# A change to a kernel

A Trainium2 kernel in Tile. Each change is traced through the code before it is run; then its result is given, and at the end why.

## The reference

~~~python
import math
import jax, jax.numpy as jnp
from jax import lax
import numpy as np
D_MODEL = 1024
BATCH = 1
SEQ = 1024
DEPTH = 2
N_MIXERS = 2
N_GLA = (DEPTH + 1) // 2
N_DIFF = DEPTH // 2
GLA_HEADS = 4
GLA_DK = D_MODEL // 2
GLA_DV = D_MODEL
GLA_HK = GLA_DK // GLA_HEADS
GLA_HV = GLA_DV // GLA_HEADS
GLA_GATE_RANK = 16
GLA_TAU = 16.0
GLA_CHUNK = 64
DIFF_HEADS = 8
DIFF_HEAD_DIM = D_MODEL // (2 * DIFF_HEADS)
Q_BLOCK = 128
D_FF = -(-8 * D_MODEL // (3 * 256)) * 256
NORM_EPS = 1e-6
SUBLN_EPS = 1e-5
kernel_name = "hybrid_gla_diffattn_swiglu"
def rmsnorm(x, g, eps=NORM_EPS):
    xf = x.astype(jnp.float32)
    y = xf * lax.rsqrt(jnp.mean(xf * xf, axis=-1, keepdims=True) + eps)
    return (y * g.astype(jnp.float32)).astype(x.dtype)
def gla_mixer(h, w_in, w_gate_a, w_gate_b, b_gate, g_norm, w_out):
    B, S, _ = h.shape
    H, HK, HV, C = GLA_HEADS, GLA_HK, GLA_HV, GLA_CHUNK
    N = S // C
    proj = h @ w_in
    q, k, v, r = jnp.split(proj, [GLA_DK, 2 * GLA_DK, 2 * GLA_DK + GLA_DV], axis=-1)
    gk = jax.nn.log_sigmoid(((h @ w_gate_a) @ w_gate_b + b_gate).astype(jnp.float32)) / GLA_TAU
    def to_chunks(t, d):
        return t.reshape(B, N, C, H, d).transpose(1, 0, 3, 2, 4).astype(jnp.float32)
    qc = to_chunks(q, HK) * (HK ** -0.5)
    kc = to_chunks(k, HK)
    vc = to_chunks(v, HV)
    gc = to_chunks(gk, HK)
    causal = jnp.tril(jnp.ones((C, C), dtype=bool))
    def step(state, inp):
        qi, ki, vi, gi = inp
        b = jnp.cumsum(gi, axis=-2)
        o_inter = jnp.einsum('bhck,bhkv->bhcv', qi * jnp.exp(b), state)
        rel = b[:, :, :, None, :] - b[:, :, None, :, :]
        rel = jnp.where(causal[:, :, None], rel, -jnp.inf)
        attn = jnp.einsum('bhik,bhjk,bhijk->bhij', qi, ki, jnp.exp(rel))
        o = o_inter + jnp.einsum('bhij,bhjv->bhiv', attn, vi)
        b_last = b[:, :, -1:, :]
        new_state = (jnp.exp(b_last[:, :, 0, :, None]) * state
                     + jnp.einsum('bhck,bhcv->bhkv', ki * jnp.exp(b_last - b), vi))
        return new_state, o
    state0 = jnp.zeros((B, H, HK, HV), jnp.float32)
    _, o = lax.scan(step, state0, (qc, kc, vc, gc))
    o = o.transpose(1, 0, 3, 2, 4).reshape(B, S, H, HV)
    o = rmsnorm(o, g_norm).astype(h.dtype)
    o = o.reshape(B, S, GLA_DV) * jax.nn.silu(r)
    return o @ w_out
def diff_mixer(h, w_in, lam_q1, lam_k1, lam_q2, lam_k2, g_norm, w_out, lambda_init):
    B, S, _ = h.shape
    H, d = DIFF_HEADS, DIFF_HEAD_DIM
    proj = h @ w_in
    q, k, v = jnp.split(proj, 3, axis=-1)
    q = q.reshape(B, S, H, 2, d).transpose(0, 2, 3, 1, 4)
    k = k.reshape(B, S, H, 2, d).transpose(0, 2, 3, 1, 4)
    v = v.reshape(B, S, H, 2 * d).transpose(0, 2, 1, 3)
    lam = (jnp.exp(jnp.sum(lam_q1.astype(jnp.float32) * lam_k1.astype(jnp.float32)))
           - jnp.exp(jnp.sum(lam_q2.astype(jnp.float32) * lam_k2.astype(jnp.float32)))
           + lambda_init)
    scale = d ** -0.5
    outs = []
    for blk in range(S // Q_BLOCK):
        q0, kend = blk * Q_BLOCK, (blk + 1) * Q_BLOCK
        qb = q[:, :, :, q0:kend]
        kb = k[:, :, :, :kend]
        vb = v[:, :, :kend]
        s = jnp.einsum('bhcqd,bhckd->bhcqk', qb, kb).astype(jnp.float32) * scale
        qpos = q0 + jnp.arange(Q_BLOCK)
        kpos = jnp.arange(kend)
        s = jnp.where(kpos[None, :] <= qpos[:, None], s, -jnp.inf)
        p = jax.nn.softmax(s, axis=-1)
        a = p[:, :, 0] - lam * p[:, :, 1]
        outs.append(jnp.einsum('bhqk,bhkv->bhqv', a.astype(vb.dtype), vb))
    o = jnp.concatenate(outs, axis=2)
    o = rmsnorm(o, g_norm, SUBLN_EPS) * (1.0 - lambda_init)
    o = o.astype(h.dtype).transpose(0, 2, 1, 3).reshape(B, S, H * 2 * d)
    return o @ w_out
def swiglu(h, w_in, w_out):
    gate, up = jnp.split(h @ w_in, 2, axis=-1)
    return (jax.nn.silu(gate) * up) @ w_out
def setup_inputs(seed: int = 0) -> dict:
    key = jax.random.key(seed)
    ks = jax.random.split(key, 20)
    D = D_MODEL
    def w(k, shape, fan_in):
        return jax.random.normal(k, shape, jnp.float32) * fan_in ** -0.5
    def gain(k, shape):
        return 1.0 + 0.02 * jax.random.normal(k, shape, jnp.float32)
    gla_in_w = 2 * GLA_DK + 2 * GLA_DV
    return {
        "x": jax.random.normal(ks[0], (BATCH, SEQ, D), jnp.float32),
        "gla_w_in": w(ks[1], (N_GLA, D, gla_in_w), D),
        "gla_w_gate_a": w(ks[2], (N_GLA, D, GLA_GATE_RANK), D),
        "gla_w_gate_b": w(ks[3], (N_GLA, GLA_GATE_RANK, GLA_DK), GLA_GATE_RANK),
        "gla_b_gate": 0.1 * jax.random.normal(ks[4], (N_GLA, GLA_DK), jnp.float32),
        "gla_norm": gain(ks[5], (N_GLA, GLA_HV)),
        "gla_w_out": w(ks[6], (N_GLA, GLA_DV, D), GLA_DV),
        "diff_w_in": w(ks[7], (N_DIFF, D, 3 * D), D),
        "diff_lam_q1": 0.1 * jax.random.normal(ks[8], (N_DIFF, DIFF_HEAD_DIM), jnp.float32),
        "diff_lam_k1": 0.1 * jax.random.normal(ks[9], (N_DIFF, DIFF_HEAD_DIM), jnp.float32),
        "diff_lam_q2": 0.1 * jax.random.normal(ks[10], (N_DIFF, DIFF_HEAD_DIM), jnp.float32),
        "diff_lam_k2": 0.1 * jax.random.normal(ks[11], (N_DIFF, DIFF_HEAD_DIM), jnp.float32),
        "diff_norm": gain(ks[12], (N_DIFF, 2 * DIFF_HEAD_DIM)),
        "diff_w_out": w(ks[13], (N_DIFF, D, D), D),
        "norm_mixer": gain(ks[14], (DEPTH, D)),
        "norm_ffn": gain(ks[15], (DEPTH, D)),
        "ffn_w_in": w(ks[16], (DEPTH, D, 2 * D_FF), D),
        "ffn_w_out": w(ks[17], (DEPTH, D_FF, D), D_FF),
        "norm_final": gain(ks[18], (D,)),
    }
def reference(x, gla_w_in, gla_w_gate_a, gla_w_gate_b, gla_b_gate, gla_norm, gla_w_out,
              diff_w_in, diff_lam_q1, diff_lam_k1, diff_lam_q2, diff_lam_k2, diff_norm,
              diff_w_out, norm_mixer, norm_ffn, ffn_w_in, ffn_w_out, norm_final):
    for i in range(DEPTH):
        h = rmsnorm(x, norm_mixer[i])
        j = i // N_MIXERS
        if i % N_MIXERS == 0:
            y = gla_mixer(h, gla_w_in[j], gla_w_gate_a[j], gla_w_gate_b[j], gla_b_gate[j],
                          gla_norm[j], gla_w_out[j])
        else:
            lambda_init = 0.8 - 0.6 * math.exp(-0.3 * i)
            y = diff_mixer(h, diff_w_in[j], diff_lam_q1[j], diff_lam_k1[j], diff_lam_q2[j],
                           diff_lam_k2[j], diff_norm[j], diff_w_out[j], lambda_init)
        x = x + y
        x = x + swiglu(rmsnorm(x, norm_ffn[i]), ffn_w_in[i], ffn_w_out[i])
    return rmsnorm(x, norm_final)
_drawn_inputs = setup_inputs
def setup_inputs(seed=0):
    import zlib
    import numpy as np
    out = dict(_drawn_inputs(seed))
    spreads = {}
    factors = {'gla_norm': 3.797,
     'diff_lam_k1': 8.0,
     'diff_lam_q2': 8.0,
     'diff_norm': 6.419,
     'norm_ffn': 2.761,
     'norm_final': 2.902}
    for name, (base, spread) in spreads.items():
        noise = np.random.default_rng([zlib.crc32(name.encode()), seed]).standard_normal(out[name].shape)
        drawn = base * np.exp(spread * noise) if base else spread * noise
        out[name] = __import__('jax').numpy.asarray(drawn.astype(out[name].dtype))
    for name, factor in factors.items():
        out[name] = (out[name] * factor).astype(out[name].dtype)
    return out
~~~

## The kernel

This version passes the check below. Parts that the changes do not touch are left out, as marked.

~~~python
import math
from contextlib import ExitStack
import concourse.bass as bass
import concourse.tile as tile
from concourse import mybir
from concourse._compat import with_exitstack
F32 = mybir.dt.float32
F32R = mybir.dt.float32r
BF16 = mybir.dt.bfloat16
U8 = mybir.dt.uint8
AF = mybir.ActivationFunctionType
ALU = mybir.AluOpType
AX = mybir.AxisListType
P = 128
S = 1024
D = 1024
KD = D // P
NH = 2
HT = S // NH
GH = 4
CPH = HT // P
DH = 8
DFT = 22
LEVELS = (64, 32, 16, 8, 4, 2, 1)
LAMBDA_INIT = 0.8 - 0.6 * math.exp(-0.3 * 1)
def merge(main, filler):
    if not main:
        return list(filler)
    out, done = [], 0
    n, k = len(main), len(filler)
    for i, f in enumerate(main):
        out.append(f)
        upto = (i + 1) * k // n
        out.extend(filler[done:upto])
        done = upto
    return out
def emit(steps):
    for f in steps:
        f()
@with_exitstack
def trunk_kernel(ctx: ExitStack, tc: tile.TileContext, xT, gin, gv, ga, gb, gout,
                 din, dv, dout, fin, fout, vecs, lamv, outT):
    nc = tc.nc
    mm = nc.tensor.matmul
    const = ctx.enter_context(tc.tile_pool(name="const", bufs=1))
    xpool = ctx.enter_context(tc.tile_pool(name="xpool", bufs=1))
    hpool = ctx.enter_context(tc.tile_pool(name="hpool", bufs=1))
    wpool = ctx.enter_context(tc.tile_pool(name="wpool", bufs=4))
    tmp = ctx.enter_context(tc.tile_pool(name="tmp", bufs=2))
    ident = const.tile([P, P], F32, name="ident")
    identb = const.tile([P, P], BF16, name="identb")
    ones = const.tile([P, P], F32, name="ones")
    cmask = const.tile([P, P], BF16, name="cmask")
    vec = const.tile([P, 48], F32, name="vec")
    neglam = const.tile([P, 1], F32, name="neglam")
    gdiff = const.tile([P, 1], F32, name="gdiff")
    eps6 = const.tile([P, 1], F32, name="eps6")
    eps5 = const.tile([P, 1], F32, name="eps5")
    xt = [[xpool.tile([P, HT], F32, name=f"x{k}_{s}") for s in range(NH)] for k in range(KD)]
    for s in range(NH):
        for k in range(KD):
            nc.sync.dma_start(out=xt[k][s], in_=xT[k * P:(k + 1) * P, s * HT:(s + 1) * HT])
    nc.scalar.dma_start(out=vec, in_=vecs)
    nc.vector.memset(ones, 1.0)
    nc.vector.memset(eps6, 1e-6)
# ... lines 66 to 72 left out
    dots = const.tile([P, 2], F32, name="dots")
    def lam_consts():
        lamb = tmp.tile([P, HT], F32, name="sq", bufs=2)[:, :256].rearrange("p (a b) -> p a b", a=4)
        nc.scalar.dma_start(out=lamb, in_=lamv.partition_broadcast(P))
        pr = tmp.tile([P, HT], F32, name="sq", bufs=2)[:, :128].rearrange("p (a b) -> p a b", a=2)
        for i in range(2):
            nc.vector.tensor_tensor(out=pr[:, i, :], in0=lamb[:, 2 * i, :], in1=lamb[:, 2 * i + 1, :], op=ALU.mult)
        nc.vector.reduce_sum(out=dots, in_=pr, axis=AX.X)
        nc.scalar.activation(out=dots, in_=dots, func=AF.Exp)
        nc.vector.tensor_tensor(out=neglam, in0=dots[:, 1:2], in1=dots[:, 0:1], op=ALU.subtract)
        nc.vector.tensor_scalar(out=neglam, in0=neglam, scalar1=-LAMBDA_INIT, scalar2=None, op0=ALU.add)
        nc.vector.tensor_scalar(out=gdiff, in0=vec[:, 42:43], scalar1=1.0 - LAMBDA_INIT, scalar2=None,
                                op0=ALU.mult)
    def load_w(src, pool=None):
        raw = wpool.tile([P, 1024], F32, name="wraw", bufs=2)
        pool = pool or wpool
        hi = pool.tile([P, 1024], F32R, name="whi")
        lo = pool.tile([P, 1024], F32R, name="wlo")
        nc.sync.dma_start(out=raw, in_=src)
        nc.scalar.copy(out=hi, in_=raw)
        nc.vector.tensor_tensor(out=lo, in0=raw, in1=hi.bitcast(F32), op=ALU.subtract)
        return hi, lo
    def split(hi, lo, src):
        ins = nc.scalar.copy(out=hi, in_=src)
        nc.vector.tensor_tensor(out=lo, in0=src, in1=hi.bitcast(F32), op=ALU.subtract)
        return ins
    def mm3(ps, ahi, alo, bhi, blo, start, stop):
        mm(ps, ahi, bhi, start=start, stop=False)
        mm(ps, ahi, blo, start=False, stop=False)
        mm(ps, alo, bhi, start=False, stop=stop)
    gemm_ps = {}
    def exp_ln_table():
        return tc.keep_in_program_order(nc.scalar.preload_act_table_set("natural_log_exp_and_others"))
    def rstd_of(sqsum, n, eps, pspool, tag):
        ps = pspool.tile([P, HT], F32, name="ps_n", tag=tag)
        mm(ps, ones, sqsum, start=True, stop=True)
        rs = tmp.tile([P, HT], F32, name="rs", bufs=1)
        t = tmp.tile([P, HT], F32, name="sq", bufs=2)
        nc.scalar.activation(out=rs, in_=ps, func=AF.Ln, scale=1.0 / n, bias=eps6 if eps == 1e-6 else eps5)
        nc.scalar.activation(out=rs, in_=rs, func=AF.Exp, scale=-0.5)
        nc.vector.scalar_tensor_tensor(out=t, in0=ps, scalar=n * eps, in1=rs, op0=ALU.add, op1=ALU.mult)
        nc.vector.scalar_tensor_tensor(out=t, in0=t, scalar=-0.5 / n, in1=rs, op0=ALU.mult, op1=ALU.mult)
        nc.vector.scalar_tensor_tensor(out=rs, in0=t, scalar=1.5, in1=rs, op0=ALU.add, op1=ALU.mult)
        return rs
    def rms_stats(s):
        acc = tmp.tile([P, HT], F32, name="sqacc", bufs=1)
        for k in range(KD):
            if k == 0:
                nc.scalar.activation(out=acc, in_=xt[k][s], func=AF.Square)
            else:
                sq = tmp.tile([P, HT], F32, name="sq", bufs=2)
                nc.scalar.activation(out=sq, in_=xt[k][s], func=AF.Square)
                nc.vector.tensor_tensor(out=acc, in0=acc, in1=sq, op=ALU.add)
        return rstd_of(acc, D, 1e-6, gemm_ps["pool"], "psA")
    hh = [[None] * NH for _ in range(KD)]
    hl = [[None] * NH for _ in range(KD)]
    def norm_h(gcol, s):
        rs = rms_stats(s)
        for k in range(KD):
            t = tmp.tile([P, HT], F32, name="sq", bufs=2)
            nc.vector.scalar_tensor_tensor(out=t, in0=xt[k][s], scalar=vec[:, gcol + k:gcol + k + 1],
                                           in1=rs, op0=ALU.mult, op1=ALU.mult)
            hh[k][s] = hpool.tile([P, HT], F32R, name=f"hh{k}_{s}")
            hl[k][s] = hpool.tile([P, HT], F32R, name=f"hl{k}_{s}")
            split(hh[k][s], hl[k][s], t)
    def h_of(s):
        return [hh[k][s] for k in range(KD)], [hl[k][s] for k in range(KD)]
    def proj_half(w, s, ps):
        hi, lo = w
        for k in range(KD):
            mm3(ps, hi[:, k * P:(k + 1) * P], lo[:, k * P:(k + 1) * P], hh[k][s], hl[k][s],
                k == 0, k == KD - 1)
    def proj_group(items, s):
        for k in range(KD):
            for (hi, lo), ps in items:
                mm3(ps, hi[:, k * P:(k + 1) * P], lo[:, k * P:(k + 1) * P], hh[k][s], hl[k][s],
                    k == 0, k == KD - 1)
    def out_half(wts, acts, s, m, pool=None):
        pool = pool or gemm_ps["pool"]
        ps = pool.tile([P, HT], F32, name="psA")
        n = len(wts)
        for i, ((hi, lo), (ah, al)) in enumerate(zip(wts, acts)):
            mm3(ps, hi[:, m * P:(m + 1) * P], lo[:, m * P:(m + 1) * P], ah, al, i == 0, i == n - 1)
        nc.vector.tensor_tensor(out=xt[m][s], in0=xt[m][s], in1=ps, op=ALU.add)
    with ExitStack() as pc:
        gp = pc.enter_context(tc.tile_pool(name="gp", bufs=1))
        psA = pc.enter_context(tc.tile_pool(name="psA", bufs=3, space=bass.MemoryType.PSUM))
        psB = pc.enter_context(tc.tile_pool(name="psB", bufs=5, space=bass.MemoryType.PSUM))
        gemm_ps["pool"] = psA
        with tc.issue_after(nc.scalar.preload_act_table_set("natural_log_exp_and_others").ins):
            norm_h(0, 0)
        spare = {"s": None, "i": 0}
        def work():
            if spare["s"] is None:
                return gp.tile([P, HT], F32, name="u", bufs=5)
            i = spare["i"] = (spare["i"] + 1) % 22
            if i >= 16:
                return gp.tile([P, HT], F32, name="u", bufs=5)
            return hpool.tile([P, HT], F32, name="u", tag=f"h{'hl'[i % 2]}{i // 2}_{spare['s']}")
        gbt = gp.tile([P, 512], F32, name="gbt")
        nc.scalar.dma_start(out=gbt, in_=gb)
        attn = [gp.tile([P, HT], F32, name=f"attn{i}") for i in range(2)]
        g1 = [gp.tile([P, HT], F32, name=f"g1_{s}") for s in range(NH)]
        umat = gp.tile([P, P], F32, name="umat")
        masks = {}
        tl = {}
        def gate1(s):
            w = load_w(ga)
            ps = psA.tile([P, HT], F32, name="psA")
            proj_half(w, s, ps)
            nc.vector.tensor_copy(out=g1[s], in_=ps)
            nc.vector.memset(g1[s][32:33, :], 1.0)
        def build_masks():
# ... lines 186 to 190 left out
            for m in LEVELS + (0,):
# ... lines 192 to 194 left out
                mk = gp.tile([P, n], U8, name=f"mask{m}")
# ... lines 196 to 206 left out
        def qk_out(which, u, ps):
            t = gp.tile([P, HT], F32, name=which, bufs=2)
            if which == "q":
                nc.scalar.mul(t, ps, 128 ** -0.5)
            else:
                nc.scalar.copy(out=t, in_=ps)
            tl[which, u] = t
        def norm_late():
            with tc.issue_after(tl["done", GH - 2].ins):
                norm_h(0, 1)
        def qkv_steps(u):
            s, h = divmod(u, GH)
            steps = []
            def qk(which, idx):
                w = load_w(gin[idx])
                ps = psA.tile([P, HT], F32, name="psA")
                proj_half(w, s, ps)
                qk_out(which, u, ps)
            def vstep(t, c):
                if t == 0:
                    c["w"] = [load_w(gv[h, i]) for i in range(2)]
                if t % 2 == 0:
                    c["ps"] = psA.tile([P, HT], F32, name="psA")
                    tl["v", u, t // 2] = gp.tile([P, 2, 256], F32, name=f"v{t // 2}", bufs=2)
# ... lines 231 to 248 left out
        def r_steps(u):
            s, h = divmod(u, GH)
            def rstep(vt):
                w = load_w(gin[8 + 2 * h + vt])
                ps = psA.tile([P, HT], F32, name="psA")
                proj_half(w, s, ps)
                t = gp.tile([P, HT], F32, name=f"sr{vt}")
                nc.scalar.copy(out=t, in_=ps)
                tl["r", u, vt] = t
            return [lambda vt=vt: rstep(vt) for vt in range(2)]
        def unit_steps(u):
# ... lines 260 to 263 left out
            def gate():
                zp = psB.tile([P, HT], F32, name="psB")
# ... lines 266 to 274 left out
                bp = psB.tile([P, HT], F32, name="psB")
                for t in range(CPH):
                    mm(bp[:, t * P:(t + 1) * P], gk[:, t * P:(t + 1) * P], umat, start=True, stop=True)
                tl["b", u] = gp.tile([P, HT], F32, name="b", bufs=2)
                nc.scalar.copy(out=tl["b", u], in_=bp)
            tl["gate", u] = gate
            def level(m):
# ... lines 282 to 286 left out
                L = work()
                Lv = v4(L)
                ps = psB.tile([P, HT], F32, name="psB")
# ... lines 290 to 305 left out
            def diag():
                q, k = tl["q", u], tl["k", u]
                ps = psB.tile([P, HT], F32, name="psB")
                for t in range(CPH):
                    sl = slice(t * P, (t + 1) * P)
                    mm(ps[:, sl], k[:, sl], q[:, sl], start=True, stop=True)
                nc.vector.copy_predicated(out=at, mask=masks[0], data=ps)
            def kdec():
# ... lines 314 to 321 left out
                tp = psB.tile([P, HT], F32, name="psB")
# ... lines 323 to 326 left out
            def qdec():
                eb = work()
                nc.scalar.activation(out=eb, in_=tl["b", u], func=AF.Exp)
                c["last"] = gp.tile([P, CPH], F32, name="last", bufs=2)
                nc.vector.tensor_copy(out=c["last"], in_=eb.rearrange("p (c t) -> p c t", t=P)[:, :, P - 1])
                nc.vector.tensor_tensor(out=eb, in0=eb, in1=tl["q", u], op=ALU.mult)
                c["qe"] = eb
            def state():
                kdT, last = c["kdT"], c["last"]
                for t in range(c["n"]):
                    if t % 2 == 0:
                        kv = psB.tile([P, HT], F32, name="psB")
# ... lines 339 to 341 left out
                    if t == CPH - 1:
                        st = gp.tile([P, 256], F32, name=f"sth{h}")
                    else:
                        st = gp.tile([P, 256], F32, name="st", bufs=3)
# ... lines 346 to 351 left out
            def outp(vt):
                ps = psB.tile([P, HT], F32, name="psB")
                vs = slice(vt * P, (vt + 1) * P)
                for t in range(CPH):
                    cc = s * CPH + t
                    sl = slice(t * P, (t + 1) * P)
                    mm(ps[:, sl], tl["v", u, t // 2][:, t % 2, vs], at[:, sl], start=True, stop=cc == 0)
                    if cc > 0:
                        mm(ps[:, sl], tl["s", h, cc][:, vs], c["qe"][:, sl], start=False, stop=True)
                o = work()
                nc.scalar.copy(out=o, in_=ps)
                c["o", vt] = o
            def norm():
                for vt in range(2):
                    nc.scalar.activation(out=tl["r", u, vt], in_=tl["r", u, vt], func=AF.Silu)
                with tc.issue_after(exp_ln_table().ins):
                    norm2()
            def norm2():
                acc = tmp.tile([P, HT], F32, name="sqacc", bufs=1)
                sq = tmp.tile([P, HT], F32, name="sq", bufs=2)
# ... lines 372 to 375 left out
                for vt in range(2):
# ... lines 377 to 380 left out
                    oh = gp.tile([P, HT], F32R, name=f"oh{vt}", bufs=1)
                    ol = gp.tile([P, HT], F32R, name=f"ol{vt}", bufs=1)
# ... lines 383 to 397 left out
        def out_steps(u):
            s, h = divmod(u, GH)
            c = {}
            def one(m):
                if m == 0:
                    c["w"] = [load_w(gout[(2 * h + i) * P:(2 * h + i + 1) * P, :]) for i in range(2)]
                out_half(c["w"], [tl["on", u, vt] for vt in range(2)], s, m)
            return [lambda m=m: one(m) for m in range(KD)]
        w0 = [load_w(ga), load_w(gin[0]), load_w(gin[4])]
        pss = [psA.tile([P, HT], F32, name="psA") for _ in range(3)]
        proj_group(list(zip(w0, pss)), 0)
        nc.vector.tensor_copy(out=g1[0], in_=pss[0])
        nc.vector.memset(g1[0][32:33, :], 1.0)
# ... lines 411 to 415 left out
        NU = NH * GH
        units = [unit_steps(0)]
        tl["gate", 0]()
        for u in range(NU):
            fill = r_steps(u)
# ... lines 421 to 424 left out
            spare["s"] = {0: 1, 1: 1, 2: 1, 4: 0, 5: 0, 6: 0}.get(u)
            st = units[u]
            if u + 1 < NU:
                units.append(unit_steps(u + 1))
                if u + 1 == GH:
                    fill.append(tl["gate", u + 1])
                else:
                    st = st[:7] + [tl["gate", u + 1]] + st[7:]
            emit(merge(st, fill))
            if u == NU - 2:
                with tc.issue_after(tl["done", u].ins):
                    norm_h(16, 0)
        emit(out_steps(NU - 1))
    def swiglu(layer, gcol, next_norm, first=0, post=None):
        with ExitStack() as pc:
            fp = pc.enter_context(tc.tile_pool(name=f"fp{layer}", bufs=2, reuse_waits="tile"))
            psF = pc.enter_context(tc.tile_pool(name=f"psF{layer}", bufs=5, space=bass.MemoryType.PSUM,
                                                reuse_waits="tile"))
            psA = pc.enter_context(tc.tile_pool(name=f"psA{layer}", bufs=3, space=bass.MemoryType.PSUM,
                                                reuse_waits="tile"))
            gemm_ps["pool"] = psA
            acts = {}
            wts = {}
            def load_in(f):
                wts[f] = (load_w(fin[layer, f]), load_w(fin[layer, DFT + f]))
            def inp(f, s):
                wg, wu = wts[f]
                pg = psA.tile([P, HT], F32, name="psA")
                proj_half(wg, s, pg)
                pu = psA.tile([P, HT], F32, name="psA")
                proj_half(wu, s, pu)
                sg = fp.tile([P, HT], F32, name="sg")
                nc.scalar.activation(out=sg, in_=pg, func=AF.Silu)
                nc.vector.tensor_tensor(out=sg, in0=sg, in1=pu, op=ALU.mult)
                ah = fp.tile([P, HT], F32R, name="ah", bufs=8)
                al = fp.tile([P, HT], F32R, name="al", bufs=8)
                split(ah, al, sg)
                acts[f, s] = (ah, al)
            def load_out(fs, pool):
                return [load_w(fout[layer, f * P:(f + 1) * P, :], pool) for f in fs]
            def outp(w, fs, s):
                for m in range(KD):
                    out_half(w, [acts[f, s] for f in fs], s, m, psF)
            load_in(0)
            load_in(1)
            inp(0, first)
            inp(1, first)
            norm_h(gcol, 1 - first)
            inp(0, 1 - first)
            inp(1, 1 - first)
            NC = DFT // 2
            for c in range(1, NC):
                for f in (2 * c, 2 * c + 1):
                    load_in(f)
                    inp(f, 0)
                    inp(f, 1)
                if c < NC - 1:
                    w = load_out((2 * c - 2, 2 * c - 1), fp)
                    outp(w, (2 * c - 2, 2 * c - 1), 0)
                    outp(w, (2 * c - 2, 2 * c - 1), 1)
            pre = exp_ln_table()
            fa, fb = (2 * NC - 4, 2 * NC - 3), (2 * NC - 2, 2 * NC - 1)
            wa = load_out(fa, fp)
            wb = load_out(fb, None)
            outp(wa, fa, 0)
            outp(wb, fb, 0)
            with tc.issue_after(pre.ins):
                next_norm()
            outp(wa, fa, 1)
            outp(wb, fb, 1)
            if post is not None:
                post()
    swiglu(0, 16, lambda: norm_h(8, 0))
    with ExitStack() as pc:
        ap = pc.enter_context(tc.tile_pool(name="ap", bufs=1, reuse_waits="tile"))
        psS = pc.enter_context(tc.tile_pool(name="psS", bufs=2, space=bass.MemoryType.PSUM, reuse_waits="tile"))
        psC = pc.enter_context(tc.tile_pool(name="psC", bufs=1, space=bass.MemoryType.PSUM, reuse_waits="tile"))
        psA = pc.enter_context(tc.tile_pool(name="psD", bufs=2, space=bass.MemoryType.PSUM, reuse_waits="tile"))
        gemm_ps["pool"] = psA
        ql = [[ap.tile([P, HT], F32R, name=f"ql{i}_{m}") for m in range(2)] for i in range(2)]
        for i in range(2):
# ... lines 506 to 509 left out
        def dproj_steps(n):
            cq, ck, cv = {}, {}, {}
            def qstep(s):
                if "w" not in cq:
                    cq["w"] = load_w(din[n])
                ps = psA.tile([P, HT], F32, name="psA")
                proj_half(cq["w"], s, ps)
                for m in range(2):
                    src = ps[64 * m:64 * m + 64, :]
                    hi = ap.tile([P, HT], F32R, name=f"qh{m}", bufs=2)
                    nc.scalar.copy(out=hi[0:64, :], in_=src)
                    nc.scalar.copy(out=hi[64:128, :], in_=src)
                    nc.vector.tensor_tensor(out=ql[s][m][0:64, :], in0=src, in1=hi[0:64, :].bitcast(F32),
                                            op=ALU.subtract)
                    tl["q", n, s, m] = (hi, ql[s][m])
            def kstep(s):
                if "w" not in ck:
                    ck["w"] = load_w(din[DH + n])
                ps = psA.tile([P, HT], F32, name="psA")
                proj_half(ck["w"], s, ps)
                for m in range(2):
                    src = ps[64 * m:64 * m + 64, :]
                    kk = ap.tile([P, HT], F32R, name=f"kk{m}", bufs=3)
                    nc.scalar.copy(out=kk[0:64, :], in_=src)
                    nc.vector.tensor_tensor(out=kk[64:128, :], in0=src, in1=kk[0:64, :].bitcast(F32),
                                            op=ALU.subtract)
                    tl["k", n, s, m] = kk
            def vstep(t):
                if t == 0:
                    cv["w"] = [load_w(dv[n // 2, i]) for i in range(2)]
                    tl["v", n // 2] = ap.tile([P, 8, 256], F32, name="vd", bufs=1)
                if t % 2 == 0:
                    cv["ps"] = psA.tile([P, HT], F32, name="psA")
# ... lines 543 to 552 left out
            Q = [lambda s=s: qstep(s) for s in range(NH)]
            K = [lambda s=s: kstep(s) for s in range(NH)]
            V = [lambda t=t: vstep(t) for t in range(8)] if n % 2 == 0 else []
            return Q, K, V
        def att_steps(n, s):
            v = n % 2
            c = {}
            def scores(i):
                W = (i + 1) * P
                o = (i % CPH) * P
                sums = []
                for m in range(2):
                    qh, qlo = tl["q", n, s, m]
                    sp = psS.tile([P, S], F32, name="sp")
# ... lines 567 to 575 left out
                    mx = ap.tile([P, 1], F32, name="mx", bufs=4)
                    nc.vector.reduce_max(out=mx, in_=sp[:, :W], axis=AX.X)
                    nc.vector.tensor_scalar(out=mx, in0=mx, scalar1=-scale, scalar2=None, op0=ALU.mult)
                    p = ap.tile([P, S], F32, name=f"p{m}", bufs=2 - m)
                    sm = ap.tile([P, 1], F32, name="sm", bufs=6)
# ... lines 581 to 591 left out
            def values(i):
                o = (i % CPH) * P
                p0 = c["p", i, 0]
                aT = ap.tile([P, S], F32, name="aT", bufs=1)
                for b0 in range(0, i + 1, 4):
                    nb = min(4, i + 1 - b0)
                    tp = psC.tile([P, HT], F32, name="psC")
# ... lines 599 to 601 left out
                if o == 0:
                    c["op"] = psC.tile([P, HT], F32, name="psO")
# ... lines 604 to 606 left out
            def dnorm():
                o = tmp.tile([P, HT], F32, name="sqacc", bufs=1)
                nc.scalar.copy(out=o, in_=c["op"])
                sq = tmp.tile([P, HT], F32, name="sq", bufs=2)
                nc.scalar.activation(out=sq, in_=o, func=AF.Square)
                rs = rstd_of(sq, 128, 1e-5, psC, "psC")
                nc.vector.scalar_tensor_tensor(out=o, in0=o, scalar=gdiff, in1=rs, op0=ALU.mult, op1=ALU.mult)
                oh = ap.tile([P, HT], F32R, name="doh", bufs=2)
                ol = ap.tile([P, HT], F32R, name="dol", bufs=2)
                split(oh, ol, o)
                tl["on", n, s] = (oh, ol)
# ... lines 618 to 625 left out
        def dout_steps(n, s):
            c = wout.setdefault(n, {})
            def one(m):
                if "w" not in c:
                    c["w"] = [load_w(dout[n * P:(n + 1) * P, :])]
                out_half(c["w"], [tl["on", n, s]], s, m)
            return [lambda m=m: one(m) for m in range(KD)]
        wout = {}
        proj = [dproj_steps(n) for n in range(DH)]
        Q, K, V = proj[0]
        emit([Q[0], K[0]] + V[:4])
        norm_h(8, 1)
        for n in range(DH - 1):
            Q, K, V = proj[n]
            dprev = dout_steps(n - 1, 1) if n > 0 else []
            if n > 0 and V:
                emit([Q[1], K[1]] + V[:4])
                emit(merge(att_steps(n, 0), merge(dprev, V[4:])))
            else:
                emit(merge(att_steps(n, 0), [Q[1], K[1]] + merge(dprev, V[4:])))
            Q, K, V = proj[n + 1]
# ... lines 647 to 650 left out
        emit(dout_steps(n, 1))
        norm_h(24, 1)
        emit(att_steps(n, 0))
        emit(dout_steps(n, 0))
    def final(s):
        rs = rms_stats(s)
        for k in range(KD):
            nc.vector.scalar_tensor_tensor(out=xt[k][s], in0=xt[k][s], scalar=vec[:, 32 + k:33 + k], in1=rs,
                                           op0=ALU.mult, op1=ALU.mult)
            nc.sync.dma_start(out=outT[k * P:(k + 1) * P, s * HT:(s + 1) * HT], in_=xt[k][s])
    swiglu(1, 24, lambda: final(0), first=1, post=lambda: final(1))
def _layout(i):
    import numpy as np
    f = lambda a: np.ascontiguousarray(np.asarray(a))
    def mtiles(w):
        k, m = w.shape
        return f(w.reshape(k // P, P, m // P, P).transpose(2, 1, 0, 3).reshape(m // P, P, (k // P) * P))
    def vtiles(w):
        k, m = w.shape
        return f(w.reshape(2, 4, P, m // 256, 256).transpose(3, 0, 2, 1, 4).reshape(m // 256, 2, P, 1024))
    a = {n: np.asarray(v) for n, v in i.items()}
    gw, dw = a["gla_w_in"][0], a["diff_w_in"][0]
    out = {}
    out["xT"] = f(a["x"][0].T)
    out["gin"] = mtiles(np.concatenate([gw[:, :1024], gw[:, 2048:]], axis=1))
    out["gv"] = vtiles(gw[:, 1024:2048])
    out["ga"] = mtiles(np.pad(a["gla_w_gate_a"][0], ((0, 0), (0, 112))))[0]
    gb = np.zeros((P, 512), np.float32)
    gb[:16] = a["gla_w_gate_b"][0]
    gb[32] = a["gla_b_gate"][0]
    out["gb"] = gb
    out["gout"] = f(a["gla_w_out"][0])
    out["din"] = mtiles(dw[:, :2048])
    out["dv"] = vtiles(dw[:, 2048:])
    out["dout"] = f(a["diff_w_out"][0])
    out["fin"] = f(np.stack([mtiles(a["ffn_w_in"][l]) for l in range(2)]))
    out["fout"] = f(a["ffn_w_out"])
    col = lambda v: v.reshape(-1, P).T
    vecs = np.zeros((P, 48), np.float32)
    for j, v in enumerate((a["norm_mixer"][0], a["norm_mixer"][1], a["norm_ffn"][0], a["norm_ffn"][1],
                           a["norm_final"])):
        vecs[:, 8 * j:8 * j + 8] = col(v)
    vecs[:, 40:42] = col(a["gla_norm"][0])
    vecs[:, 42:43] = col(a["diff_norm"][0])
    out["vecs"] = vecs
    out["lamv"] = f(np.stack([a[n][0] for n in ("diff_lam_q1", "diff_lam_k1", "diff_lam_q2", "diff_lam_k2")]))
    return out
_ORDER = ["xT", "gin", "gv", "ga", "gb", "gout", "din", "dv", "dout", "fin", "fout", "vecs", "lamv"]
def kernel(**inputs):
# ... lines 700 to 707 left out
    for name in _ORDER:
        a = lay[name]
        arrays[f"in_{name}"] = a
        args.append(nc.dram_tensor(f"in_{name}", a.shape, _mybir.dt.from_np(a.dtype), kind="ExternalInput").ap())
    args.append(nc.dram_tensor("out_0", (D, S), _mybir.dt.float32, kind="ExternalOutput").ap())
# ... lines 713 to 717 left out
~~~

## The check

Each version is built for the chip and then run in the instruction-level simulator with its race detector on. The run must end, and the outputs must be finite and agree with the reference within bounds. A version can fail by a data race, a semaphore race, a deadlock, NaN or inf, wrong values, a read of memory that it has not written, or a refusal by the build. The simulator fills memory that was never written with NaN and refuses most reads of bytes that still belong to an earlier tile. Tile gives a tile its slot at its first write; tiles of one tag take their slots in the order in which the code first writes them, while other ready work may be reordered; a deadlock over slots is found when the kernel is built. The race detector takes semaphore waits and drains, with what follows from them, as order. Queue order serves between TensorE's matmuls and transposes, except in the row-tile case below; on another engine it does not order a compute instruction's write after an earlier compute instruction's read, whatever the distance. It also counts as data races, when nothing orders them, two engines on one PSUM bank and 32-partition quadrant, reads included; two matmuls from different row tiles of one tiling mode into one bank and quadrant; and two Pool instructions in which different Q7 cores both read or both write the same 16 partitions, the cores being counted from each operand's start partition. A wait on an engine's compute instruction covers its earlier compute instructions. Most reads of SBUF or PSUM bytes last written under another tensor's name are refused, padding included.

## Change 1, to the kernel above

~~~diff
--- before.py
+++ after.py
@@ -21,6 +21,7 @@
 CPH = HT // P
 DH = 8
 DFT = 22
+KS = 3
 LEVELS = (64, 32, 16, 8, 4, 2, 1)
 LAMBDA_INIT = 0.8 - 0.6 * math.exp(-0.3 * 1)
 def merge(main, filler):
@@ -45,7 +46,6 @@
     const = ctx.enter_context(tc.tile_pool(name="const", bufs=1))
     xpool = ctx.enter_context(tc.tile_pool(name="xpool", bufs=1))
     hpool = ctx.enter_context(tc.tile_pool(name="hpool", bufs=1))
-    wpool = ctx.enter_context(tc.tile_pool(name="wpool", bufs=4))
     tmp = ctx.enter_context(tc.tile_pool(name="tmp", bufs=2))
     ident = const.tile([P, P], F32, name="ident")
     identb = const.tile([P, P], BF16, name="identb")
@@ -83,11 +83,11 @@
         nc.vector.tensor_scalar(out=neglam, in0=neglam, scalar1=-LAMBDA_INIT, scalar2=None, op0=ALU.add)
         nc.vector.tensor_scalar(out=gdiff, in0=vec[:, 42:43], scalar1=1.0 - LAMBDA_INIT, scalar2=None,
                                 op0=ALU.mult)
-    def load_w(src, pool=None):
-        raw = wpool.tile([P, 1024], F32, name="wraw", bufs=2)
-        pool = pool or wpool
-        hi = pool.tile([P, 1024], F32R, name="whi")
-        lo = pool.tile([P, 1024], F32R, name="wlo")
+    wp = {}
+    def load_w(src):
+        raw = wp["pool"].tile([P, 1024], F32, name="wraw", bufs=2)
+        hi = wp["pool"].tile([P, 1024], F32R, name="whi")
+        lo = wp["pool"].tile([P, 1024], F32R, name="wlo")
         nc.sync.dma_start(out=raw, in_=src)
         nc.scalar.copy(out=hi, in_=raw)
         nc.vector.tensor_tensor(out=lo, in0=raw, in1=hi.bitcast(F32), op=ALU.subtract)
@@ -155,6 +155,7 @@
             mm3(ps, hi[:, m * P:(m + 1) * P], lo[:, m * P:(m + 1) * P], ah, al, i == 0, i == n - 1)
         nc.vector.tensor_tensor(out=xt[m][s], in0=xt[m][s], in1=ps, op=ALU.add)
     with ExitStack() as pc:
+        wp["pool"] = pc.enter_context(tc.tile_pool(name="wpool0", bufs=4))
         gp = pc.enter_context(tc.tile_pool(name="gp", bufs=1))
         psA = pc.enter_context(tc.tile_pool(name="psA", bufs=3, space=bass.MemoryType.PSUM))
         psB = pc.enter_context(tc.tile_pool(name="psB", bufs=5, space=bass.MemoryType.PSUM))
@@ -436,66 +437,253 @@
                     norm_h(16, 0)
         emit(out_steps(NU - 1))
     def swiglu(layer, gcol, next_norm, first=0, post=None):
+        a, b = first, 1 - first
+        JS = range(KS)
+        KP = range(2 * KS, KD)
         with ExitStack() as pc:
-            fp = pc.enter_context(tc.tile_pool(name=f"fp{layer}", bufs=2, reuse_waits="tile"))
-            psF = pc.enter_context(tc.tile_pool(name=f"psF{layer}", bufs=5, space=bass.MemoryType.PSUM,
+            fp = pc.enter_context(tc.tile_pool(name=f"fp{layer}", bufs=1, reuse_waits="tile"))
+            psP = pc.enter_context(tc.tile_pool(name=f"psP{layer}", bufs=6, space=bass.MemoryType.PSUM,
                                                 reuse_waits="tile"))
-            psA = pc.enter_context(tc.tile_pool(name=f"psA{layer}", bufs=3, space=bass.MemoryType.PSUM,
+            psF = pc.enter_context(tc.tile_pool(name=f"psF{layer}", bufs=2, space=bass.MemoryType.PSUM,
                                                 reuse_waits="tile"))
-            gemm_ps["pool"] = psA
-            acts = {}
-            wts = {}
-            def load_in(f):
-                wts[f] = (load_w(fin[layer, f]), load_w(fin[layer, DFT + f]))
-            def inp(f, s):
-                wg, wu = wts[f]
-                pg = psA.tile([P, HT], F32, name="psA")
-                proj_half(wg, s, pg)
-                pu = psA.tile([P, HT], F32, name="psA")
-                proj_half(wu, s, pu)
-                sg = fp.tile([P, HT], F32, name="sg")
-                nc.scalar.activation(out=sg, in_=pg, func=AF.Silu)
-                nc.vector.tensor_tensor(out=sg, in0=sg, in1=pu, op=ALU.mult)
-                ah = fp.tile([P, HT], F32R, name="ah", bufs=8)
-                al = fp.tile([P, HT], F32R, name="al", bufs=8)
-                split(ah, al, sg)
+            gemm_ps["pool"] = psF
+            acts, W, st = {}, {}, {}
+            W1 = 2 * KS * P
+            def bank():
+                return psP.tile([P, HT], F32, name="psP")
+            def ftile(name, shape=HT, dt=F32, bufs=1):
+                return fp.tile([P, shape], dt, name=name, bufs=bufs)
+            def blocks(hi, lo, n, o=0):
+                return [(hi[:, o + j * P:o + (j + 1) * P], lo[:, o + j * P:o + (j + 1) * P]) for j in range(n)]
+            def prep_gate(f, early=False):
+                w = W[f] = {}
+                raw = w["raw_g"] = ftile("wraw", 1024, bufs=2)
+                nc.sync.dma_start(out=raw, in_=fin[layer, f])
+                if early:
+                    g = []
+                    for i in range(2):
+                        hi, lo = ftile("woh", dt=F32R, bufs=2), ftile("wol", dt=F32R, bufs=2)
+                        split(hi, lo, raw[:, i * 512:(i + 1) * 512])
+                        g += blocks(hi, lo, 4)
+                else:
+                    hi, lo = ftile("gh", 1024, F32R), ftile("gl", 1024, F32R)
+                    split(hi, lo, raw)
+                    g = blocks(hi, lo, KD)
+                w["A11"], w["A12"], w["Ag"] = g[:KS], g[KS:2 * KS], g[2 * KS:]
+            def prep_up(f):
+                w = W[f]
+                rg = w["raw_g"]
+                ru = ftile("wraw", 1024, bufs=2)
+                nc.sync.dma_start(out=ru, in_=fin[layer, DFT + f])
+                n = KS * P
+                tt = nc.vector.tensor_tensor
+                uh, ul = ftile("uh", 1024 - n, F32R), ftile("ul", 1024 - n, F32R)
+                split(uh, ul, ru[:, n:])
+                u = blocks(uh, ul, KD - KS)
+                w["A22"], w["Au"] = u[:KS], u[KS:]
+                tt(out=rg[:, :n], in0=rg[:, :n], in1=ru[:, :n], op=ALU.subtract)
+                tt(out=ru[:, :n], in0=ru[:, :n], in1=ru[:, n:2 * n], op=ALU.add)
+                tt(out=ru[:, n:2 * n], in0=ru[:, n:2 * n], in1=rg[:, :n], op=ALU.subtract)
+                s12h, s12l = ftile("s12h", 2 * n, F32R), ftile("s12l", 2 * n, F32R)
+                split(s12h, s12l, ru[:, :2 * n])
+                tt(out=rg[:, n:2 * n], in0=rg[:, n:2 * n], in1=ru[:, n:2 * n], op=ALU.subtract)
+                s34h, s34l = ftile("s34h", 2 * n, F32R), ftile("s34l", 2 * n, F32R)
+                split(s34h, s34l, rg[:, :2 * n])
+                w["S1"], w["S2"] = blocks(s12h, s12l, KS), blocks(s12h, s12l, KS, n)
+                w["S3"], w["S4"] = blocks(s34h, s34l, KS), blocks(s34h, s34l, KS, n)
+            def prod(ps, terms, cont=False):
+                n = len(terms)
+                for i, ((ah, al), (bh, bl)) in enumerate(terms):
+                    s = i == 0 and not cont
+                    mm(ps, ah, bh, start=s, stop=False, skip_group_check=cont)
+                    mm(ps, ah, bl, start=False, stop=False, skip_group_check=cont)
+                    mm(ps, al, bh, start=False, stop=i == n - 1, skip_group_check=cont)
+            B = {}
+            def plain(s):
+                return [(hh[k][s], hl[k][s]) for k in KP]
+            def pairs(f, wn, bn):
+                return list(zip(W[f][wn], B[bn]))
+            tt = nc.vector.tensor_tensor
+            def t_p1(f, early):
+                return ftile("ah", bufs=4) if early else tmp.tile([P, HT], F32, name="rs", bufs=1)
+            def first_part(f, early=False):
+                d = st[f] = {}
+                d["A"] = bank()
+                prod(d["A"], pairs(f, "A11", "B11"))
+                d["p1"] = t_p1(f, early)
+                nc.scalar.copy(out=d["p1"], in_=d["A"])
+            def p2(f):
+                d = st[f]
+                prod(d["A"], pairs(f, "A12", "B21") + list(zip(W[f]["Ag"], plain(a))), cont=True)
+                d["sg"] = ftile("sg")
+                nc.scalar.activation(out=d["sg"], in_=d["A"], func=AF.Silu)
+            def p6(f):
+                d = st[f]
+                d["B"] = bank()
+                prod(d["B"], pairs(f, "S2", "T2"))
+                d["u2"] = tmp.tile([P, HT], F32, name="sq", bufs=2)
+                tt(out=d["u2"], in0=d["p1"], in1=d["B"], op=ALU.add)
+            def p5(f):
+                d = st[f]
+                d["C"] = bank()
+                prod(d["C"], pairs(f, "S1", "T1"))
+                d["p5"] = tmp.tile([P, HT], F32, name="sqacc", bufs=1)
+                nc.scalar.copy(out=d["p5"], in_=d["C"])
+            def plain_up_b(f):
+                d = st[f]
+                if len(KP):
+                    d["H"] = bank()
+                    prod(d["H"], list(zip(W[f]["Au"], plain(b))))
+            def p7(f):
+                d = st[f]
+                prod(d["B"], pairs(f, "S3", "T3"), cont=True)
+                d["u3"] = tmp.tile([P, HT], F32, name="sq", bufs=2)
+                tt(out=d["u3"], in0=d["p1"], in1=d["B"], op=ALU.add)
+            def p3(f, early=False):
+                d = st[f]
+                terms = pairs(f, "S4", "B22") + list(zip(W[f]["Ag"], plain(b)))
+                if early:
+                    d["G"] = bank()
+                    prod(d["G"], terms)
+                else:
+                    prod(d["C"], terms, cont=True)
+            def p3_out(f):
+                d = st[f]
+                if "G" in d:
+                    tt(out=d["u2"], in0=d["u2"], in1=d["p5"], op=ALU.add)
+                    tt(out=d["u2"], in0=d["u2"], in1=d["G"], op=ALU.add)
+                else:
+                    tt(out=d["u2"], in0=d["u2"], in1=d["C"], op=ALU.add)
+                nc.scalar.activation(out=d["u2"], in_=d["u2"], func=AF.Silu)
+                if "H" in d:
+                    tt(out=d["p5"], in0=d["p5"], in1=d["H"], op=ALU.add)
+            def p4(f):
+                d = st[f]
+                prod(d["B"], pairs(f, "A22", "T4") + list(zip(W[f]["Au"], plain(a))), cont=True)
+                tt(out=d["p1"], in0=d["p1"], in1=d["B"], op=ALU.add)
+                finish(f, a, d["p1"], d["sg"])
+                tt(out=d["u3"], in0=d["u3"], in1=d["p5"], op=ALU.add)
+                finish(f, b, d["u3"], d["u2"])
+            def finish(f, s, up, gate):
+                tt(out=up, in0=up, in1=gate, op=ALU.mult)
+                ah, al = act_tiles(f, s)
+                split(ah, al, up)
                 acts[f, s] = (ah, al)
-            def load_out(fs, pool):
-                return [load_w(fout[layer, f * P:(f + 1) * P, :], pool) for f in fs]
-            def outp(w, fs, s):
-                for m in range(KD):
-                    out_half(w, [acts[f, s] for f in fs], s, m, psF)
-            load_in(0)
-            load_in(1)
-            inp(0, first)
-            inp(1, first)
-            norm_h(gcol, 1 - first)
-            inp(0, 1 - first)
-            inp(1, 1 - first)
+            def act_tiles(f, s):
+                if f >= DFT - 2 and s == b:
+                    i = f - (DFT - 2)
+                    return [hpool.tile([P, HT], F32R, name=f"h{c}{i}_{b}") for c in "hl"]
+                return ftile("ah", dt=F32R, bufs=4), ftile("al", dt=F32R, bufs=4)
+            def load_out(f, mh, tiles=None):
+                raw = ftile("woraw", bufs=2)
+                nc.sync.dma_start(out=raw, in_=fout[layer, f * P:(f + 1) * P, mh * HT:(mh + 1) * HT])
+                if tiles is None:
+                    tiles = ftile("woh", dt=F32R, bufs=2), ftile("wol", dt=F32R, bufs=2)
+                split(*tiles, raw)
+                return tiles
+            def outp(w, fs, s, mh):
+                for i in range(4):
+                    m = 4 * mh + i
+                    ps = psF.tile([P, HT], F32, name="psA")
+                    for j, (hi, lo) in enumerate(w):
+                        mm3(ps, hi[:, i * P:(i + 1) * P], lo[:, i * P:(i + 1) * P], *acts[fs[j], s],
+                            j == 0, j == len(w) - 1)
+                    tt(out=xt[m][s], in0=xt[m][s], in1=ps, op=ALU.add)
+            def out_chunk(fs, ss):
+                for mh in range(2):
+                    w = [load_out(f, mh) for f in fs]
+                    for s in ss:
+                        outp(w, fs, s, mh)
+            def t_tiles(n, j):
+                if n == 1:
+                    return [hpool.tile([P, HT], F32R, name=f"h{c}{j}_{b}") for c in "hl"]
+                return [ftile(f"t{n}{c}{j}", dt=F32R) for c in "hl"]
+            def whole(t, k):
+                tt(out=t, in0=hh[k][a].bitcast(F32), in1=hl[k][a].bitcast(F32), op=ALU.add)
+                return t
+            def normed(k, rs, t):
+                nc.vector.scalar_tensor_tensor(out=t, in0=xt[k][b], scalar=vec[:, gcol + k:gcol + k + 1],
+                                               in1=rs, op0=ALU.mult, op1=ALU.mult)
+                return t
+            def keep(k, t):
+                hh[k][b] = hpool.tile([P, HT], F32R, name=f"hh{k}_{b}")
+                hl[k][b] = hpool.tile([P, HT], F32R, name=f"hl{k}_{b}")
+                split(hh[k][b], hl[k][b], t)
+            def norm_b():
+                c["d11"] = [whole(ftile(f"t4h{j}"), j) for j in JS]
+                c["d21"] = [whole(ftile(f"t3l{j}"), KS + j) for j in JS]
+                rs = c["rs"] = rms_stats(b)
+                for k in KP:
+                    keep(k, normed(k, rs, tmp.tile([P, HT], F32, name="sq", bufs=2)))
+                c["t22"] = []
+                for j in JS:
+                    t = normed(KS + j, rs, ftile("al", bufs=4))
+                    keep(KS + j, t)
+                    c["t22"].append(t)
+                B["B22"] = [(hh[KS + j][b], hl[KS + j][b]) for j in JS]
+            def combos():
+                t1, t2, t4 = c["d11"], c["t22"], c["d21"]
+                t3 = [ftile("ah" if j > 3 - KS else "al", bufs=4) for j in JS]
+                for j in JS:
+                    normed(j, c["rs"], t3[j])
+                    tt(out=t1[j], in0=t3[j], in1=t1[j], op=ALU.subtract)
+                    tt(out=t3[j], in0=t2[j], in1=t3[j], op=ALU.subtract)
+                    tt(out=t2[j], in0=t2[j], in1=t1[j], op=ALU.subtract)
+                    tt(out=t4[j], in0=t4[j], in1=t2[j], op=ALU.subtract)
+                for n, t in ((2, t2), (1, t1), (4, t4), (3, t3)):
+                    B[f"T{n}"] = [t_tiles(n, j) for j in JS]
+                    for j in JS:
+                        split(*B[f"T{n}"][j], t[j])
+            c = {}
+            B["B11"] = [(hh[j][a], hl[j][a]) for j in JS]
+            B["B21"] = [(hh[KS + j][a], hl[KS + j][a]) for j in JS]
+            prep_gate(0)
+            first_part(0, True)
+            p2(0)
+            prep_up(0)
+            prep_gate(1, True)
+            first_part(1, True)
+            p2(1)
+            norm_b()
+            plain_up_b(0)
+            p3(0, True)
+            combos()
+            p6(0)
+            p5(0)
+            p7(0)
+            p3_out(0)
+            p4(0)
             NC = DFT // 2
-            for c in range(1, NC):
-                for f in (2 * c, 2 * c + 1):
-                    load_in(f)
-                    inp(f, 0)
-                    inp(f, 1)
-                if c < NC - 1:
-                    w = load_out((2 * c - 2, 2 * c - 1), fp)
-                    outp(w, (2 * c - 2, 2 * c - 1), 0)
-                    outp(w, (2 * c - 2, 2 * c - 1), 1)
-            pre = exp_ln_table()
-            fa, fb = (2 * NC - 4, 2 * NC - 3), (2 * NC - 2, 2 * NC - 1)
-            wa = load_out(fa, fp)
-            wb = load_out(fb, None)
-            outp(wa, fa, 0)
-            outp(wb, fb, 0)
-            with tc.issue_after(pre.ins):
+            for i in range(NC):
+                for f in (2 * i, 2 * i + 1):
+                    if f == 0:
+                        continue
+                    if f > 1:
+                        prep_gate(f)
+                    prep_up(f)
+                    if f > 1:
+                        first_part(f)
+                    p6(f)
+                    p5(f)
+                    plain_up_b(f)
+                    if f > 1:
+                        p2(f)
+                    p7(f)
+                    p3(f)
+                    p3_out(f)
+                    p4(f)
+                out_chunk((2 * i, 2 * i + 1), (a, b) if i < NC - 2 else (a,))
+            with tc.issue_after(exp_ln_table().ins):
                 next_norm()
-            outp(wa, fa, 1)
-            outp(wb, fb, 1)
+            fs = tuple(range(DFT - 4, DFT))
+            slots = [[(2, 0), (2, 1), (2, 2), (3, 0)], [(3, 1), (3, 2), (4, 0), (4, 1)]]
+            for mh in range(2):
+                outp([load_out(f, mh, t_tiles(*slots[mh][i])) for i, f in enumerate(fs)], fs, b, mh)
             if post is not None:
                 post()
     swiglu(0, 16, lambda: norm_h(8, 0))
     with ExitStack() as pc:
+        wp["pool"] = pc.enter_context(tc.tile_pool(name="wpool1", bufs=4, reuse_waits="tile"))
         ap = pc.enter_context(tc.tile_pool(name="ap", bufs=1, reuse_waits="tile"))
         psS = pc.enter_context(tc.tile_pool(name="psS", bufs=2, space=bass.MemoryType.PSUM, reuse_waits="tile"))
         psC = pc.enter_context(tc.tile_pool(name="psC", bufs=1, space=bass.MemoryType.PSUM, reuse_waits="tile"))
~~~

### Trace

**Step 1. The diff, hunk by hunk.**
- `KS = 3`: a constant, the number of 128-row blocks per Strassen-like sub-block.
- The shared `wpool` goes away.
- `load_w` takes its tiles from `wp["pool"]`: tags `wraw` (2), `whi`, `wlo` (4 each).
- The GLA block opens `wpool0`; the attention block opens `wpool1` with `reuse_waits="tile"`.
- `swiglu` is rewritten: pools `fp` (bufs 1), `psP` (6 banks), `psF` (2 banks). Seven products replace eight, over k blocks 0..2 and 3..5; blocks 6 and 7 (`KP`) stay plain. Borrowed tags: `sq`, `rs`, `sqacc` of `tmp`, and `hh*`/`hl*` of `hpool`.
- The two calls `swiglu(0, 16, lambda: norm_h(8, 0))` and `swiglu(1, 24, lambda: final(0), first=1, post=lambda: final(1))` are not altered.

**Step 2. `load_w` and its pools.** Is it ever called with no pool open, or with the old second argument? GLA sets `wp["pool"]` first thing in its block, attention likewise, and the new `swiglu` calls only its own `prep_*` and `load_out`. Every printed caller passes one argument. Closed by the two `wp["pool"] = ...` lines.

**Step 3. SBUF in the new `swiglu`, bytes per partition.** `wraw` 8192; `woh`+`wol` 8192; `gh`+`gl` 8192; `uh`+`ul` 2 x 640 x 4 = 5120; `s12h`, `s12l`, `s34h`, `s34l` 4 x 3072 = 12288; `ah`+`al` 16384; `sg` 2048; `woraw` 4096; t2, t3, t4 pieces 18 x 2048 = 36864. The sum is 101376. `xpool` 32768, `hpool` 65536, `tmp` 8192 and visible constants about 1888 bring 209760. The Trainium skill gives about 208 KiB usable, so about 3,100 remain. Lines 66 to 72 are left out, but nothing printed exceeds the limit. PSUM is 6 + 2 = 8 banks, exactly full.

**Step 4. Algebra of the weights.** `rg[:n]` becomes A11-A21 = S3. `ru[:n]` becomes A21+A22 = S1. `ru[n:2n]` becomes A22-S3 = A21+A22-A11 = S2. `rg[n:2n]` becomes A12-S2 = S4. The split of `ru[:, n:]` into `uh`, `ul` precedes the overwriting in code, and Tile orders the write after the read. Names match: `s12` holds S1 and S2, `s34` holds S3 and S4.

**Step 5. Algebra of the activations.** In `combos`, t3 starts as B12; t1 = B12-B11; t3 = B22-B12; t2 = B22-T1; t4 = B21-T2. Outputs: gate a = P1+P2; gate b = P1+P6+P5+P3; up a = P1+P6+P7+A22·T4; up b = P1+P6+P7+P5. Those are Winograd's sums with T4's sign flipped and P4 added. The plain blocks enter through `Ag` and `Au`: a in `p2` and `p4`, b in `p3` and `H`. For f=0, `G` replaces the continued `C`, and `p3_out` adds `p5` and `G` separately. Consistent.

**Step 6. Continued accumulation.** `prod(..., cont=True)` adds to a bank after it was read, with `start=False`. Do the written-bits survive? The Trainium skill's PSUM page says only a TensorE write clears bits, one flagged as first over its own bank, and that a synchronised mid-group read is allowed. Each `psP` tile has a bank to itself, so nobody else's start clears it.

**Step 7. Slots at the start.** Banks in first-write order: A0, A1, H0, G0, B0, C0, six in all; B1 follows once A0 is released by its Silu. `sg` has one slot, so the Silu of `p2(1)` waits for `p4(0)`; `p4(0)` needs nothing of that Silu, and other ready work may pass it. `ah`: p1(0), p1(1), t3[1], t3[2]; when `finish(0, a)` wants a new one, t3[1] is already split and free. `al`: three t22 and t3[0], all released by `combos`. `rs` is held by the norm through `combos`, and the early p1 tiles avoid it.

`t4h{j}` holds B11 until the T1 split, then takes T4; `t3l{j}` holds B21 until the T4 split, then takes T3. The order 2, 1, 4, 3 permits both.

**Step 8. Slots at the end.** `act_tiles(20, b)` takes `hh0_b` and `hl0_b`, where T1[0] lives, although `p5(21)` still reads T1[0]. Is there a cycle? The split in `p4(20)` waits for `p5(21)`. That matmul needs S1 of f=21, a bank and T1. `prep_up(21)` needs slots freed by f=20's products, not by that split. u3(20) holds one `sq` slot, u2(21) takes the other, and u3(21) comes only after `p5(21)`. No edge returns to the split, so no cycle. For f=21 the tags are `hh1_b`, `hl1_b`, whose readers come earlier in code.

**Step 9. Middle trip.** For i=1, f=2: `p1` goes to `rs`, freed by the previous finish; A, B, C and H are four banks; acts take the four `ah` and `al` slots freed by `out_chunk((0, 1), (a, b))`. That closes.

**Step 10. The tail, layer 0.** a=0, b=1. For i=9 and i=10, `out_chunk(..., (a, b) if i < NC - 2 else (a,))` completes only s=0. Then `next_norm()` is `norm_h(8, 0)`, which reads `xt[k][0]`: complete. It rewrites the `_0` tags, while acts of f=20 and 21 for b lie in the `_1` tags. The last `outp(..., fs, b, mh)` completes s=1. Correct.

**Step 11. The tail, layer 1.** `first=1` gives a=1, b=0. Does `final(0)` still see a complete half? For i=9 and i=10 only s=1 gets its `outp`. Then `next_norm()` is `final(0)`: it takes `rms_stats(0)`, scales `xt[k][0]` in place and issues `nc.sync.dma_start(out=outT[...], in_=xt[k][s])`. At that point half 0 lacks f = 18, 19, 20, 21. Only afterwards does `outp(..., fs, b, mh)` add those to `xt[m][0]`, behind the output DMA by Tile's write-after-read order. The old tail named the halves by number: `outp(wa, fa, 0)` and `outp(wb, fb, 0)` before `next_norm()`, whatever `first` was. The new tail goes by a and b, and the call was not adapted.

**Step 12. Size of the error.** Half the tokens are normalised and stored without 4 of 22 hidden tiles of the last FFN. With `norm_ffn` scaled by 2.761 that FFN's output is a large part of the residual, so the error is tens of percent in places. `final(1)` in `post` is right. Every value stays finite, and the order is a proper one, so no race arises.

**Step 13. Weighing.** The slot waits of steps 7 and 8 are possible build concerns but show no cycle, and space fits on the printed lines. The fault of step 11 is certain on every schedule that preserves program dependencies. The forecast is a run that ends with finite but wrong values in columns 0 to 511 of `outT`.

Verdict before the run: it gives wrong values (chance of passing: 3 in 100).

### Result

The version gave wrong values.

~~~text
output 0 (1, 1024, 1024): relative error 1.759e-01 (under 2e-2 is asked for); farthest at (0, 406, 643): 0.06911157071590424 for -4.065275192260742
~~~

## Trying a fix

Step 11 found this fault. The message's farthest element, token 406 of channel 643, lies in half 0, which `final(0)` stores too early; the relative error 1.759e-01 fits four missing tiles there. The call must pass the finished half a=1 first and half 0 in `post`.

~~~diff
--- before.py
+++ after.py
@@ -847,5 +847,5 @@
                                            op0=ALU.mult, op1=ALU.mult)
             nc.sync.dma_start(out=outT[k * P:(k + 1) * P, s * HT:(s + 1) * HT], in_=xt[k][s])
-    swiglu(1, 24, lambda: final(0), first=1, post=lambda: final(1))
+    swiglu(1, 24, lambda: final(1), first=1, post=lambda: final(0))
 def _layout(i):
     import numpy as np
~~~

With a=1, every `out_chunk` has completed half 1 when `final(1)` runs, and `post` stores half 0 after the last `outp`. Layer 0 already passes its half a. No tile, slot or byte is added, and `final` touches no `hpool` tag, so the remaining acts survive. The run that ended already cleared races and deadlocks for nearly the same order. A smaller numeric fault hidden under 1.759e-01 is the remaining risk. Chance of passing: 93 in 100.

The patched version passed the check.

The run confirms the cure within the check's bounds; the patched version was not run on a chip. The patch changes what is read: each `final` now normalises a half whose last addition precedes it. The whole rewrite is kept. The `swiglu(0, ...)` call needs no mending.

## Why change 1 failed

The deciding rule comes from the code: `next_norm()` may only read the half that the tail has finished, and the rewritten tail finishes half `a = first`. Before the change the tail finished half 0 ahead of `next_norm()`, whatever `first` was. A chip would store the same wrong values, since the error lies in the program's own order of reads and writes; not run.

The trace in hindsight. The forecast was right. Step 11 decided it by running the tail with `first=1`; step 10 had shown why layer 0 with `first=0` is unharmed.

Step 3 had left lines 66 to 72 open, and steps 7 and 8 leaned on how Tile allots slots. The failing run reached its outputs, so the build found neither a lack of space nor a slot cycle. The patched version, differing only in the last call, passed; in the simulator that also supports the sums of steps 4 and 5 and the continued accumulation of step 6. No second fault showed. Step 9 is wrong in one detail: for f=2 the `rs` slot is freed by the last `normed` of `combos`, since `p1` of f=0 and f=1 lay in `ah` tiles; only from f=3 on does the previous `finish` free it. The forecast did not rest on this.

To carry over. Where a rewrite makes a function's tail go by `a`/`b` instead of fixed half numbers, run the tail for every call with its real `first`, and check that each callback reads a half whose last accumulation stands before it.
